# A change to a kernel

A Trainium2 kernel in raw Bass. Each change is traced through the code before it is run; then its result is given, and at the end why.

## The inputs

From the reference program:

~~~python
D_MODEL = 1024
BATCH = 1
SEQ = 512
DEPTH = 2
N_A = DEPTH // 2
N_B = DEPTH - N_A
H_A = 4
DK_A = D_MODEL // H_A
DV_A = 2 * DK_A
WIDTH_A = H_A * DV_A
CHUNK = 128
ROPE_BASE_A = 10000.0
H_B = 16
QK_NOPE = 128
QK_ROPE = 64
V_HEAD = 128
Q_LORA = 768
KV_LORA = 512
WIDTH_B = H_B * V_HEAD
Q_BLOCK = 128
ROPE_BASE_B = 10000.0
IN_A = H_A * DK_A * 2 + WIDTH_A + WIDTH_A
IN_B = Q_LORA + WIDTH_B
DEEPNORM_ALPHA = (2.0 * DEPTH) ** 0.25
DEEPNORM_BETA = (8.0 * DEPTH) ** -0.25
DEPTH_2 = 1
MIX_WIDTH = D_MODEL
POOL_WIDTH = MIX_WIDTH // 2
POOL_WINDOWS = (2, 4, 8, 16)
N_POOL_GROUPS = len(POOL_WINDOWS)
POOL_GROUP = POOL_WIDTH // N_POOL_GROUPS
NA_WIDTH = MIX_WIDTH - POOL_WIDTH
NA_HEAD_DIM = 64
NA_HEADS = NA_WIDTH // NA_HEAD_DIM
GRID_W = 64
WIN_ROWS = 8
WIN_COLS = 16
COL_BLOCK = 16
COL_BAND = 2 * WIN_COLS
N_COL_BLOCKS = GRID_W // COL_BLOCK
D_FF = 4 * D_MODEL
IN_WIDTH = POOL_WIDTH + 3 * NA_WIDTH
EPS = 1e-6
_drawn_inputs = setup_inputs
def setup_inputs(seed=0):
    out = dict(first_inputs(seed))
    for name, value in second_inputs(seed + 1).items():
        if name != "x":
            out[name + "_2"] = value
    return out
def setup_inputs(seed=0):
    import zlib
    import numpy as np
    out = dict(_drawn_inputs(seed))
    spreads = {}
    factors = {'b_q_norm': 8.0,
     'kv_norm': 8.0,
     'norm_mix_g_2': 4.723,
     'norm_mlp_g_2': 3.364,
     'final_g_2': 2.868}
    for name, (base, spread) in spreads.items():
        noise = np.random.default_rng([zlib.crc32(name.encode()), seed]).standard_normal(out[name].shape)
        drawn = base * np.exp(spread * noise) if base else spread * noise
        out[name] = __import__('jax').numpy.asarray(drawn.astype(out[name].dtype))
    for name, factor in factors.items():
        out[name] = (out[name] * factor).astype(out[name].dtype)
    return out
~~~

## The kernel

This version passes the check below. Parts that the changes do not touch are left out, as marked.

~~~python
from contextlib import ExitStack
import numpy as np
import concourse.bass as bass
from concourse import mybir
F32 = mybir.dt.float32
F32R = mybir.dt.float32r
BF16 = mybir.dt.bfloat16
ALU = mybir.AluOpType
ACT = mybir.ActivationFunctionType
AX = mybir.AxisListType.X
P = 128
SEQ = 512
DM = 1024
TT = SEQ // P
KX = DM // P
# ... lines 16 to 19 left out
HA, DKA, DVA = 4, 256, 512
VT = DVA // P
HB, NOPE, ROPE, VH = 16, 128, 64, 128
QLORA, KVLORA = 768, 512
KQ, KC = QLORA // P, KVLORA // P
PAIRS = HB // 2
SCALE_B = float(NOPE + ROPE) ** -0.5
# ... lines 27 to 33 left out
SCALE_N = float(DHN) ** -0.5
BAND_START = [min(max(j * BLK - 8, 0), GRID - BAND) for j in range(NBLK)]
BIAS_W = BAND + 16
DFF = 4 * DM
KF = DFF // P
# ... lines 39 to 44 stand in the diff
M0 = B0 + 5
BO = M0 + 3 * PAIRS
L0 = BO + 8
WO = L0 + 8
UP = WO + 4
DN = UP + 16
PANELS = DN + 16
APART = (B0, L0, UP)
# ... lines 53 to 61 left out
        self.eng, self.sem, self.n, self.i, self.per = eng, sem, 0, 0, 0
# ... lines 63 to 72 left out
def program(nc, t, out):
    with ExitStack() as ctx:
        def sb(name, shape, dt=F32, where=ctx):
            return where.enter_context(nc.sbuf_tensor(name, shape, dt))
# ... lines 77 to 79 left out
        def sem(name):
            return ctx.enter_context(nc.semaphore(name))
        bank = [ctx.enter_context(nc.psum_tensor(f"bank{i}", [P, 512], F32)) for i in range(8)]
# ... lines 83 to 95 left out
        xhi = sb("xhi", [P, KX, SEQ], F32R)
        xlo = sb("xlo", [P, KX, SEQ], F32R)
        xres = sb("xres", [P, TT, DM])
        grow = sb("grow", [P, DM])
        ident = sb("ident", [P, P])
# ... lines 101 to 124 left out
        with ExitStack() as h:
# ... lines 126 to 131 left out
            kr_hi = sb("kr_hi", [P, SEQ], F32R, h)
            kr_lo = sb("kr_lo", [P, 2, SEQ], F32R, h)
            rope_b = sb("rope_b", [P, 2, SEQ], F32, h)
            mask = sb("mask", [P, SEQ], F32, h)
            rtmp = grow[:, :].rearrange("p (a n) -> p a n", a=2)
# ... lines 137 to 145 stand in the diff
                qr = sb("qr", [P, 2, SEQ], F32R, g)
                kn_hi = sb("kn_hi", [P, 2, SEQ], F32R, g)
                kn_lo = sb("kn_lo", [P, 2, SEQ], F32R, g)
                vb_hi = sb("vb_hi", [P, TT, 2 * VH], F32R, g)
# ... lines 150 to 204 left out
        w_lo = sem("w_lo")
        f_hi = sem("f_hi")
        f_lo = sem("f_lo")
        half_done = sem("half_done")
        aux = {n: sem(f"ld_{n}") for n in ("x", "const", "decay", "kr", "rows", "rows2", "ropeb", "bias",
# ... lines 210 to 249 left out
        b_w = sem("b_w")
        b_wl = sem("b_wl")
# ... lines 252 to 259 left out
        b_clo = sem("b_clo")
        b_ql = sem("b_ql")
        b_qss = sem("b_qss")
        b_qms = sem("b_qms")
        b_qsd = sem("b_qsd")
        b_qrs = sem("b_qrs")
        b_qtok = sem("b_qtok")
        b_qtl = sem("b_qtl")
# ... lines 268 to 273 stand in the diff
        b_krlo = sem("b_krlo")
        m_q = sem("m_q")
        m_qr32 = sem("m_qr32")
        m_qhi = sem("m_qhi")
        m_qlo = sem("m_qlo")
# ... lines 279 to 336 left out
        def parts(p):
            if p in APART:
                return whi_a, wlo_a
            i = (p + sum(p > b for b in APART)) % 2
            return whi[i], wlo[i]
        def split_dots(pe, dst, a_hi, a_lo, b_hi, b_lo, start, stop):
            pe.matmul(dst, a_hi, b_hi, start=start, stop=False)
            pe.matmul(dst, a_hi, b_lo, start=False, stop=False)
            return pe.matmul(dst, a_lo, b_hi, start=False, stop=stop)
        block = ctx.enter_context(nc.Block())
        @block.sync
        def _(sp):
            def load(p, width=PAN, n=0):
                if p >= 2:
                    sp.wait_ge(w_lo, 2 * n + 2 * (p - 1))
                sp.dma_start(stage[p % 2][:, 0:width],
                             t["w"][bass.ds(n + p, 1), :, 0:width].rearrange("a p n -> (a p) n")
                             ).then_inc(landed[p % 2], 16)
            for c in range(4):
                r = slice(c * 512, (c + 1) * 512)
                sp.dma_start(stage[0][:, r], t["w"][0, :, r]).then_inc(first[c] if c < 3 else landed[0], 16)
            load(1)
            sp.dma_start(rope_a[:, :, :], t["rope_a"]).then_inc(aux["const"], 16)
            sp.dma_start(ident[:, :], t["ident"]).then_inc(aux["const"], 16)
            sp.dma_start(cols[:, :], t["cols"]).then_inc(aux["const"], 16)
# ... lines 362 to 368 stand in the diff
                    sp.dma_start(t["o_spill"][bass.ds(2 * pair + e, 1), :, :].rearrange("a p n -> (a p) n"),
                                 gt[:, e, :]).then_inc(m_st[e], 16)
            for j in range(6):
                load(M0 + j, PANEL if j % 3 == 0 else PAN)
            with sp.Fori(1, PAIRS // 2) as i:
                for s in range(2):
                    load(M0 + 3 * s, PANEL, 6 * i)
                    store(2 * i + (s - 2))
                    load(M0 + 3 * s + 1, PAN, 6 * i)
                    load(M0 + 3 * s + 2, PAN, 6 * i)
            load(BO)
            store(PAIRS - 2)
            load(BO + 1)
            sp.wait_ge(m_kv, 4 * PAIRS)
            for c4 in range(4):
                if c4 == 3:
                    load(BO + 2)
# ... lines 386 to 390 left out
            with sp.Fori(0, (L0 + 2 - BO) // 2) as i:
                for j in range(2):
                    load(BO + 3 + j, PAN, 2 * i)
            load(L0 + 5)
# ... lines 395 to 407 left out
            load(L0 + 6)
            load(L0 + 7)
            band(2)
            band(3)
            for p in range(WO, UP):
                load(p)
            with sp.Fori(0, (PANELS - UP) // 2) as i:
                for j in range(2):
                    load(UP + j, PAN, 2 * i)
# ... lines 417 to 423 left out
        def _(pool):
            def split_lo(p, width=PAN, n=0):
                for s in range(2):
                    pool.wait_ge(w_hi, 2 * n + (2 * p + s + 1))
                    r = slice(s * width // 2, (s + 1) * width // 2)
                    hi, lo = parts(p)
                    pool.tensor_tensor(lo[:, r], stage[p % 2][:, r], hi[:, r].bitcast(F32), ALU.subtract
                                       ).then_inc(w_lo, 1)
            for c in range(4):
                r = slice(c * 512, (c + 1) * 512)
                pool.wait_ge(f_hi, c + 1)
                pool.tensor_tensor(wlo[0][:, r], stage[0][:, r], whi[0][:, r].bitcast(F32), ALU.subtract
                                   ).then_inc(w_lo if c >= 2 else f_lo, 1)
            split_lo(1)
            with pool.Fori(1, AO // 2) as i:
                for j in range(2):
                    split_lo(j, PAN, 2 * i)
            split_lo(AO)
# ... lines 442 to 444 left out
                    pool.wait_ge(a_o, 4 * HA)
                pool.tensor_tensor(ar_lo[:, kk, :], oT[:, kk, :], ar_hi[:, kk, :].bitcast(F32), ALU.subtract
                                   ).then_inc(ar_l, 1)
            split_lo(AO + 1)
# ... lines 449 to 456 stand in the diff
            with pool.Fori(0, (L0 - BO) // 2) as i:
                for j in range(2):
                    split_lo(BO + j, PAN, 2 * i)
            for p in range(L0, L0 + 6):
                split_lo(p)
            def quarter(p, s):
                (hi, lo), r = parts(p), slice(s * PAN // 4, (s + 1) * PAN // 4)
                pool.wait_ge(w_hi, 2 * p + s // 2 + 1)
                last = pool.tensor_tensor(lo[:, r], stage[p % 2][:, r], hi[:, r].bitcast(F32), ALU.subtract)
                if s % 2:
                    last.then_inc(w_lo, 1)
# ... lines 468 to 488 left out
            split_lo(WO + 1)
            for p in range(WO + 2, UP + 1):
                split_lo(p)
            with pool.Fori(0, (PANELS - UP - 2) // 2) as i:
                for j in range(2):
                    split_lo(UP + 1 + j, PAN, 2 * i)
            split_lo(PANELS - 1)
        @block.tensor
        def _(pe):
            def panel(p, nk):
                return [w[:, 0:PANEL // nk * nk if nk == KQ else PAN].rearrange("p (k n) -> p k n", k=nk)
                        for w in parts(p)]
            def need(p, n, nk, k):
                if k in (0, nk // 2):
                    pe.wait_ge(w_lo, 2 * n + (2 * p + 1 + (k > 0)))
            def tiles(p, n, nk, parts, moving, lo, hi, before, signal):
                wh, wl = panel(p, nk)
                for m in range(lo, hi):
                    before(m)
                    for k in range(nk):
                        if m == lo:
                            need(p, n, nk, k)
                        c = slice(m * P, (m + 1) * P)
                        last = split_dots(pe, parts[m][:, :], wh[:, k, c], wl[:, k, c],
                                          moving[0][:, k, :], moving[1][:, k, :], k == 0, k == nk - 1)
                    last.then_inc(signal, 1)
            def token_tiles(p, n, nk, k0, dst, start, stop, before, signal):
                wh, wl = panel(p, nk)
                for q in range(TT):
                    before(q)
                    for k in range(nk):
                        if q == 0:
                            need(p, n, nk, k)
                        r = slice(q * P, (q + 1) * P)
                        last = split_dots(pe, dst(q), xhi[:, k0 + k, r], xlo[:, k0 + k, r],
                                          wh[:, k, :], wl[:, k, :], start and k == 0, stop and k == nk - 1)
                    if stop:
                        last.then_inc(signal, 1)
                if not stop:
                    last.then_inc(half_done, 1)
            def nothing(_):
                pass
            def turn_x(src, ready, count, q):
                pe.wait_ge(ready, count + q + 1)
                for k in range(KX):
                    last = pe.transpose(bank[2 * q + k // 4][:, k % 4 * P:k % 4 * P + P],
                                        src[:, q, k * P:(k + 1) * P], ident[:, :])
                    if k % 4 == 3:
                        last.then_inc(xt_t, 1)
            def first_product(src, ready, count, round_, p, signal, turned):
                def half(c, q, k0=0, k1=4):
                    wh, wl = panel(p + c, 4)
                    pe.wait_ge(xt_lo, KX * round_ + 2 * q + c + 1)
                    for k in range(k0, k1):
                        if q == 0:
                            need(p + c, 0, 4, k)
                        r = slice(q * P, (q + 1) * P)
                        last = split_dots(pe, bank[2 * q][:, :], xhi[:, 4 * c + k, r], xlo[:, 4 * c + k, r],
                                          wh[:, k, :], wl[:, k, :], c == 0 and k == 0, c == 1 and k == 3)
# ... lines 548 to 563 left out
                half(0, 3).then_inc(half_done, 1)
                half(1, 2, 2, 4).then_inc(signal, 1)
                half(1, 3).then_inc(signal, 1)
            def project_out(p0, nk, hi, lo, a0, free=None, turn=None, order=range(TT)):
                def half(n, j, first):
                    wh, wl = panel(p0 + j, 2)
                    for b in range(2):
# ... lines 571 to 573 left out
                        for q in order if first and b == 0 else range(TT):
                            if first and b == 0 and free:
                                free(q)
                            for c in range(2):
                                w = slice(c * 512, c * 512 + 512)
                                r = slice(q * P, (q + 1) * P)
                                last = split_dots(pe, bank[2 * q + c][:, :], hi[:, kk % 4, r], lo[:, kk % 4, r],
                                                  wh[:, b, w], wl[:, b, w], first and kk == 0, False)
                    last.then_inc(half_done, 1)
# ... lines 583 to 587 left out
                for q, j in LAST:
# ... lines 589 to 591 left out
                    wh, wl = panel(p, 2)
                    for kk, c in ((0, 0), (0, 1), (1, 0), (1, 1)) if q == 0 else ((0, 0), (1, 0), (0, 1), (1, 1)):
# ... lines 594 to 596 left out
                        w = slice(c * 512, c * 512 + 512)
                        r = slice(q * P, (q + 1) * P)
                        last = split_dots(pe, bank[2 * q + c][:, :], hi[:, 2 * j + kk, r], lo[:, 2 * j + kk, r],
                                          wh[:, kk, w], wl[:, kk, w], False, j == 1 and kk == 1)
                        if j == 1 and kk == 1:
                            last.then_inc(y_done, 1)
                    if (q, j) == (3, 0):
                        last.then_inc(half_done, 1)
            A, B, E, O = bank[0:4], bank[4:8], bank[0::2], bank[1::2]
# ... lines 606 to 608 left out
            def rest(h, n):
                token_tiles(A0 + 2, n, 4, 0, lambda q: A[q][:, :], True, False,
                            lambda q: pe.wait_ge(a_gt, 4 * h + (q + 1)), a_v)
                token_tiles(A0 + 3, n, 4, 4, lambda q: A[q][:, :], False, True, nothing, a_v)
                pe.wait_ge(a_qklo, 4 * h + 4)
                for kt in range(TT):
                    for d in range(2):
                        r = slice(kt * P, (kt + 1) * P)
                        last = split_dots(pe, B[kt][:, 0:SEQ - kt * P], qk_hi[:, 2 + d, r], qk_lo[:, 2 + d, r],
                                          qk_hi[:, d, kt * P:], qk_lo[:, d, kt * P:], d == 0, d == 1)
                    last.then_inc(a_s, 1)
                tiles(A0 + 4, n, KX, A, (xhi, xlo), 0, 2, lambda m: pe.wait_ge(a_vlo, 4 * h + (m + 1)), a_g)
                pe.wait_ge(a_vlo, 4 * h + 4)
                for q in range(TT):
                    pe.wait_ge(a_slo, 4 * h + (q + 1))
                    for kt in range(q + 1):
                        r = slice(KT_AT[kt] + (q - kt) * P, KT_AT[kt] + (q - kt + 1) * P)
                        last = split_dots(pe, B[q][:, :], s_hi[:, r], s_lo[:, r], v_hi[:, kt, :], v_lo[:, kt, :],
                                          kt == 0, kt == q)
                    last.then_inc(a_o, 1)
                tiles(A0 + 5, n, KX, A[2:], (xhi, xlo), 0, 2, nothing, a_g)
                pe.wait_ge(aux["const"], 48)
                pe.wait_ge(a_on, 4 * h + 4)
                for j in range(VT):
                    for q in range(TT):
                        last = pe.transpose(B[j][:, q * P:(q + 1) * P], work[:, q, j * P:(j + 1) * P], ident[:, :])
                    last.then_inc(a_t, 1)
            wh, wl = panel(A0, KX)
            for k in range(KX):
                c = k // 2
                f = [slice(m * P, (m + 1) * P) for m in range(2)]
                pe.wait_ge(f_hi, c + 1)
                pe.wait_ge(xt_hi, k + 1)
                for m in range(2):
                    pe.matmul(B[m][:, :], wh[:, k, f[m]], xhi[:, k, :], start=k == 0, stop=False)
                pe.wait_ge(xt_lo, k + 1)
                for m in range(2):
                    pe.matmul(B[m][:, :], wh[:, k, f[m]], xlo[:, k, :], start=False, stop=False)
                pe.wait_ge(w_lo if c >= 2 else f_lo, c - 1 if c >= 2 else c + 1)
                for m in range(2):
                    last = pe.matmul(B[m][:, :], wl[:, k, f[m]], xhi[:, k, :], start=False, stop=k == KX - 1)
                    if k == KX - 1:
                        last.then_inc(a_qk, 1)
            tiles(A0 + 1, 0, KX, B[2:], (xhi, xlo), 0, 2, nothing, a_qk)
            rest(0, 0)
            with pe.Fori(1, HA) as h:
                n = 6 * h
                tiles(A0, n, KX, B, (xhi, xlo), 0, 2, lambda m: pe.wait_ge(a_ot, 4 * h + (m + 1)), a_qk)
                tiles(A0 + 1, n, KX, B[2:], (xhi, xlo), 0, 2, lambda m: pe.wait_ge(a_ot, 4 * h + (m + 3)),
                      a_qk)
                rest(h, n)
# ... lines 660 to 662 left out
            first_product(xres, n_x, 0, 1, B0, b_c, 2)
            token_tiles(B0 + 2, 0, 4, 0, lambda q: O[q][:, :], True, False, nothing, b_ql)
            pe.wait_ge(b_ctok, TT)
            for j in range(KC):
                for q in range(TT):
# ... lines 668 to 689 stand in the diff
                for s in range(2):
                    n = 6 * it
                    p = M0 + 3 * s
                    def c(per, k):
# ... lines 694 to 699 left out
                    wh, wl = panel(p + 1, KC)
                    for q in range(TT):
                        for k in range(KC):
                            r = slice(q * P, (q + 1) * P)
                            last = split_dots(pe, bank[2 + q // 2][:, q % 2 * 256:q % 2 * 256 + 256],
                                              c_hi[:, k, r], c_lo[:, k, r], wh[:, k, 256:512], wl[:, k, 256:512],
# ... lines 706 to 708 left out
                    def score(e, q, i):
                        w = (q + 1) * P
                        r = slice(q * P, w)
# ... lines 712 to 721 left out
                    def turn(e, i):
# ... lines 723 to 728 left out
                        last = pe.transpose(dst[min(kt, 2)][:, at:at + P], prob[:, src:src + P], ident[:, :])
                        if i in (3, 6, 9):
                            last.then_inc(m_t, 1)
                    def attend(e, dst):
                        for kt in range(TT):
                            if kt < 3:
                                pe.wait_ge(m_ptlo, c(6, 3 * e + kt + 1))
                            r = slice(KT_AT[kt], KT_AT[kt] + SEQ - kt * P)
                            last = split_dots(pe, dst[:, kt * P:], vb_hi[:, kt, e * VH:(e + 1) * VH],
# ... lines 738 to 740 left out
                    def gate_product(m, i):
                        wh, wl = panel(p + 2, KX)
                        k, f = i // 3, slice(m * P, (m + 1) * P)
                        if m == 0 and i % 3 == 0:
                            need(p + 2, n, KX, k)
                        left, right = ((wh, xhi), (wh, xlo), (wl, xhi))[i % 3]
# ... lines 747 to 778 left out
            def mix(g):
# ... lines 780 to 785 left out
                split_dots(pe, bank[(2, 3, 0, 2)[g]][:, :], wp_hi[:, g, :], wp_lo[:, g, :], pool_hi[:, :], pool_lo[:, :],
                           True, True).then_inc(l_mix, 1)
            def feature(p, m, i, signal):
                k = i // 3
                wh, wl = panel(p, KX)
                if m == 0 and i % 3 == 0:
                    need(p, 0, KX, k)
                left, right = ((wh, xhi), (wh, xlo), (wl, xhi))[i % 3]
# ... lines 794 to 814 left out
            def mixed(kk, b):
                wh, wl = panel(WO + kk // 2, 2)
                q, c = b // 2, b % 2
                r, w = slice(q * P, (q + 1) * P), slice(c * 512, c * 512 + 512)
                hi, lo = (xhi, xlo) if kk < 4 else (cr_hi, cr_lo)
                return split_dots(pe, bank[b][:, :], hi[:, kk % 4, r], lo[:, kk % 4, r], wh[:, kk % 2, w],
                                  wl[:, kk % 2, w], kk == 0, kk == KX - 1)
# ... lines 822 to 907 left out
            for b in (0, 1, 2, 3, 4, 5, 6, 7):
                if b == 2:
# ... lines 910 to 912 left out
                    last.then_inc(half_done, 1)
# ... lines 914 to 918 left out
            last.then_inc(half_done, 1)
            for q, j in LAST:
# ... lines 921 to 929 left out
                if (q, j) == (3, 0):
                    last.then_inc(half_done, 1)
            for s in range(2):
                pe.wait_ge(xt_lo, 3 * KX + 4 * (s + 1))
                r = slice(256 * s, 256 * s + 256)
                for m in range(3):
# ... lines 936 to 938 left out
                    wh, wl = panel(UP + m // 2, KX)
# ... lines 940 to 955 left out
        def _(act):
            def split_hi(p, used=None, count=0, width=PAN, n=0):
                act.wait_ge(landed[p % 2], 8 * n + 16 * (p // 2 + 1))
                if used is not None:
                    act.wait_ge(used, count)
                for s in range(2):
                    r = slice(s * width // 2, (s + 1) * width // 2)
                    act.activation(parts(p)[0][:, r], stage[p % 2][:, r], ACT.Copy).then_inc(w_hi, 1)
            def copy(dst, src, signal, scale=1.0):
                act.activation(dst, src, ACT.Copy, scale=scale).then_inc(signal, 1)
            def first_tiles(src, hi, k0=0, count=4):
                for kk in range(k0, k0 + count):
                    copy(hi[:, kk, :], src[:, kk, :], ar_h)
            def project_out(p0, nk, src, hi, done, ready=None):
# ... lines 970 to 972 left out
                def half(j, n, k):
                    split_hi(p0 + j, half_done, n + (done + j - 1), PAN, n)
                    for b in range(2):
                        copy(hi[:, (2 * j + b) % 4, :], src[:, bass.ds(k + (2 * j + b), 1), :].rearrange(
# ... lines 977 to 980 left out
            def norms(y0, ln=None, rms=None, squares_to=None, scratch=None, round_=None, next_panel=None, done=0):
# ... lines 982 to 995 left out
                def transposed(q):
                    for c in range(2):
                        act.wait_ge(xt_t, KX * (round_ - 1) + 2 * q + c + 1)
                        copy(xhi[:, 4 * c:4 * c + 4, q * P:(q + 1) * P],
                             bank[2 * q + c][:, :].rearrange("p (k n) -> p k n", k=4), xt_hi)
                split_hi(next_panel)
                if ln is None:
# ... lines 1003 to 1007 left out
                    split_hi(next_panel + 1, half_done, done)
# ... lines 1009 to 1011 left out
                elif rms is None:
# ... lines 1013 to 1015 left out
                    split_hi(next_panel + 1, half_done, done)
# ... lines 1017 to 1021 left out
                else:
# ... lines 1023 to 1027 left out
                    split_hi(next_panel + 1, half_done, done)
# ... lines 1029 to 1038 left out
            for c in range(4):
                r = slice(c * 512, (c + 1) * 512)
                act.wait_ge(first[c] if c < 3 else landed[0], 16)
                copy(whi[0][:, r], stage[0][:, r], f_hi)
                act.wait_ge(xt_ld[c], 16)
                for k in (2 * c, 2 * c + 1):
                    copy(xhi[:, k, :], xt_view[:, k, :], xt_hi)
# ... lines 1046 to 1048 left out
            act.dma_start(xres[:, :, :], t["x"]).then_inc(aux["x"], 16)
            A, B, E, O = bank[0:4], bank[4:8], bank[0::2], bank[1::2]
            def head(h, last=False):
                n = 6 * h
                split_hi(A0 + 1, a_g, 4 * h + 4, PAN, n)
                act.wait_ge(a_dec, 4 * h + 4)
                act.dma_start(decay[:, :], t["decay"][bass.ds(h, 1), :, :].rearrange("a p n -> (a p) n")
                              ).then_inc(aux["decay"], 16)
                for m in range(4):
                    if m % 2 == 0:
                        split_hi(A0 + 2 + m // 2, a_qk, 4 * h + (m + 2), PAN, n)
                    act.wait_ge(a_q32, 4 * h + (m + 1))
                    copy(qk_hi[:, m, :], work[:, m % 2 * 2, :], a_qkhi)
                split_hi(A0 + 4, half_done, h + 1, PAN, n)
                for q in range(TT):
                    act.wait_ge(a_v, 4 * h + (q + 1))
                    copy(v_hi[:, q, :], A[q][:, :], a_vhi)
                split_hi(A0 + 5, a_v, 4 * h + 4, PAN, n)
                for kt in range(TT):
                    act.wait_ge(a_dec, 4 * h + (kt + 5))
                    copy(s_hi[:, KT_AT[kt]:KT_AT[kt] + SEQ - kt * P], work[:, kt, 0:SEQ - kt * P], a_shi)
# ... lines 1070 to 1074 left out
                split_hi(A0 + 6, a_g, 4 * h + 6, PAN, n)
# ... lines 1076 to 1087 left out
            def outputs(k):
                if k == HA * VT - 4:
                    act.wait_ge(a_ot, 4 * HA + 4)
                elif k == 4:
                    act.dma_start(rows[:, :, :], t["ln"][0]).then_inc(aux["rows"], 16)
                    split_hi(AO + 1, a_g, 4 * HA + 4)
            project_out(AO, HA * VT, oT, ar_hi, HA, outputs)
# ... lines 1095 to 1106 stand in the diff
                               ).then_inc(b_css, 1)
            act.wait_ge(b_cms, 1)
            act.activation(small[:, 1, 0:TT], small[:, 0, 0:TT], ACT.Sqrt).then_inc(b_csd, 1)
            act.wait_ge(b_crs, 1)
            for q in range(TT):
                copy(c_tok[:, q, :], E[q][:, :], b_ctok, small[:, 2, q:q + 1])
            split_hi(B0 + 3, b_c, TT)
# ... lines 1114 to 1120 stand in the diff
                               ).then_inc(b_qss, 1)
            split_hi(M0, b_ql, TT, PANEL)
            for q in range(TT):
                act.wait_ge(b_ql, TT + q + 1)
                act.activation(q_tok[:, q, 512:768], E[q][:, 0:256], ACT.Square, accum_out=small[:, 3, q:q + 1]
# ... lines 1126 to 1129 left out
                copy(q_tok[:, q, 0:512], O[q][:, :], b_qtok, small[:, 2, 4 + q:5 + q])
            for j in range(KQ):
                act.wait_ge(b_qt, j + 1)
                copy(ql_hi[:, j, :], bank[j][:, :], b_qhi, cols[:, COL_QG + j:COL_QG + j + 1])
            act.wait_ge(b_kr32, 1)
            copy(kr_hi[:, :], rtmp[:, 0, :], b_krhi)
            def pairs(it, last=False):
                for s in range(2):
                    n = 6 * it
                    p = M0 + 3 * s
                    def c(per, k):
                        return 2 * per * it + (per * s + k)
                    split_hi(p + 1, m_g, c(2, 2), PAN, n)
                    act.wait_ge(m_q, c(3, 2))
                    copy(qn_hi[:, 0, :], bank[4][:, :], m_qhi)
                    act.wait_ge(m_qr32, c(1, 1))
                    for e in range(2):
                        f = slice(ROPE * e, ROPE * e + ROPE)
                        copy(qr[f, e, :], rtmp[f, 0, :], m_qhi)
                    act.wait_ge(m_q, c(3, 3))
                    copy(qn_hi[:, 1, :], bank[5][:, :], m_qhi)
                    split_hi(p + 2, m_q, c(3, 3), PAN, n)
                    for m in range(2):
                        act.wait_ge(m_kv, c(4, m + 1))
                        copy(kn_hi[:, m, :], bank[m][:, :], m_kvhi)
                    for m in range(2):
                        act.wait_ge(m_kv, c(4, m + 3))
                        copy(vb_hi[:, 2 * m:2 * m + 2, :].rearrange("p t n -> p (t n)"), bank[2 + m][:, :], m_kvhi)
# ... lines 1158 to 1165 left out
                    def turned(e, b):
                        w = (512, 384, 384)[b]
                        act.wait_ge(m_t, c(6, 3 * e + b + 1))
                        copy(pt_hi[:, (0, 512, 896)[b]:(0, 512, 896)[b] + w], bank[1 + e + b][:, 0:w], m_pthi)
# ... lines 1170 to 1174 left out
                    split_hi(p + 3, m_kv, c(4, 4), PANEL, n)
# ... lines 1176 to 1190 left out
            def outputs_b(k):
                if k == 4:
                    split_hi(BO + 1, m_g, 2 * PAIRS + 2)
                    act.wait_ge(m_og, 2 * PAIRS + 2)
                    act.dma_start(rows2[:, :, :], t["ln"][1]).then_inc(aux["rows2"], 16)
                    act.dma_start(grow[:, :], t["grow"][0]).then_inc(aux["grow"], 16)
                    act.dma_start(bias[:, :, :, :], t["bias"]).then_inc(aux["bias"], 16)
                    act.dma_start(edge[:, :, :], t["edge"]).then_inc(aux["edge"], 16)
# ... lines 1199 to 1203 left out
            act.dma_start(grow[:, :], t["grow"][1]).then_inc(aux["grow"], 16)
            act.dma_start(wp[:, :, :], t["wp"]).then_inc(aux["wp"], 16)
            act.dma_start(mixT[:, 0:2, :], t["static"]).then_inc(aux["static"], 16)
            split_hi(L0 + 2, y_done, 4 * TT)
            act.wait_ge(aux["wp"], 16)
            for q in range(TT):
                act.wait_ge(l_v, q + 1)
                copy(v_tok[:, q, :], E[q][:, :], l_vt)
            act.wait_ge(half_done, HA + 17)
            copy(wp_hi[:, :, :], wp[:, :, :], l_w)
            split_hi(L0 + 3, l_v, TT)
            act.wait_ge(l_vt, TT)
            act.dma_start(t["v_spill"].rearrange("(t p) n -> p t n", p=P), v_tok[:, :, :]).then_inc(vst, 16)
            def static(b):
                act.wait_ge(aux["static"], 16)
                for e in range(2):
                    other = slice(DHN * (1 - e), DHN * (1 - e) + DHN)
                    for a in range(2):
                        copy(nz[b][other, 1 + 2 * a, e, :], mixT[other, a, :], l_mk)
            def band_hi(hp):
# ... lines 1224 to 1227 left out
                copy(nv_hi[:, b, :, :], nv[:, b, :, :], l_bhi)
            def padded(g):
                act.wait_ge(l_u, g + 1)
                copy(upad[g][:, PAD:PAD + SEQ], bank[(1, 3, 0, 1)[g]][:, :], l_up)
            def pooled_hi(g):
# ... lines 1233 to 1235 left out
                copy(pool_hi[:, :], win[:, 0, 0:SEQ], l_phi)
            def mixed(g):
                act.wait_ge(l_mk, 8)
                act.wait_ge(l_mix, g + 1)
                copy(mixT[:, g, :], bank[(2, 3, 0, 2)[g]][:, :], l_mo, cols[:, COL_PS + g:COL_PS + g + 1])
            def queries(hp):
                z = nz[hp % 2]
                act.wait_ge(l_q, 2 * hp + 1)
                for e in range(2):
                    f = slice(DHN * e, DHN * e + DHN)
                    copy(by_block(z[f, 0, e, :]), from_rows(bank[0][f, :]), l_qhi)
            def keys(hp):
                z = nz[hp % 2]
                act.wait_ge(l_q, 2 * hp + 2)
                for e in range(2):
                    f = slice(DHN * e, DHN * e + DHN)
                    copy(z[f, 2, e, :], bank[1][f, :], l_qhi, SCALE_N)
# ... lines 1253 to 1273 left out
            for i in range(NS + 3):
# ... lines 1275 to 1304 left out
                if i in (12, 13):
# ... lines 1306 to 1308 left out
                    act.activation(parts(WO)[0][:, r], stage[w][:, r], ACT.Copy).then_inc(w_hi, 1)
# ... lines 1310 to 1341 left out
            act.dma_start(grow[:, :], t["grow"][2]).then_inc(aux["grow"], 16)
# ... lines 1343 to 1381 left out
        def _(dve):
            own = Own(dve, dv)
            def lo_of(dst, src, hi, signal):
                dve.tensor_tensor(dst, src, hi.bitcast(F32), ALU.subtract).then_inc(signal, 1)
# ... lines 1386 to 1398 left out
            def norms(y0, ln=None, rms=None, gb=None, centred=None, result=None, round_=None):
# ... lines 1400 to 1434 left out
                def transposed(q):
                    for c in range(2):
                        dve.wait_ge(xt_hi, KX * round_ + 2 * q + c + 1)
                        lo_of(xlo[:, 4 * c:4 * c + 4, q * P:(q + 1) * P],
                              bank[2 * q + c][:, :].rearrange("p (k n) -> p k n", k=4),
                              xhi[:, 4 * c:4 * c + 4, q * P:(q + 1) * P], xt_lo)
# ... lines 1441 to 1504 left out
            for k in range(KX):
                dve.wait_ge(xt_hi, k + 1)
                lo_of(xlo[:, k, :], xt_view[:, k, :], xhi[:, k, :], xt_lo)
            A, B, E, O = bank[0:4], bank[4:8], bank[0::2], bank[1::2]
            dve.wait_ge(aux["const"], 48)
            cos, sin = rope_a[:, 0, :], rope_a[:, 1, :]
            with dve.Fori(0, HA) as h:
                own.enter(h, 17)
                for a in range(2):
# ... lines 1514 to 1524 left out
                    for m in range(2):
                        dve.wait_ge(a_qkhi, 4 * h + (2 * a + m + 1))
                        lo_of(qk_lo[:, 2 * a + m, :], work[:, 2 * m, :], qk_hi[:, 2 * a + m, :], a_qklo)
                for q in range(TT):
                    dve.wait_ge(a_vhi, 4 * h + (q + 1))
                    lo_of(v_lo[:, q, :], A[q][:, :], v_hi[:, q, :], a_vlo)
                dve.wait_ge(aux["decay"], 16 * h + 16)
# ... lines 1532 to 1536 left out
                for kt in range(TT):
                    w = SEQ - kt * P
                    dve.wait_ge(a_shi, 4 * h + (kt + 1))
                    lo_of(s_lo[:, KT_AT[kt]:KT_AT[kt] + w], work[:, kt, 0:w], s_hi[:, KT_AT[kt]:KT_AT[kt] + w], a_slo)
# ... lines 1541 to 1571 left out
                gated(2)
                gated(3)
            own.leave(HA)
            project_out(HA * VT, oT, ar_hi, ar_lo, 0)
            dve.wait_ge(aux["rows"], 16)
# ... lines 1577 to 1583 stand in the diff
            dve.wait_ge(b_csd, 1)
            dve.reciprocal(small[:, 2, 0:TT], small[:, 1, 0:TT]).then_inc(b_crs, 1)
            dve.wait_ge(aux["ropeb"], 16)
            def rotate(src, signal):
                own.mark(dve.tensor_tensor(rtmp[:, 0, :], src, rope_b[:, 0, :], ALU.mult))
                for g in range(4):
                    a, b = 32 * g, 32 * (g ^ 1)
                    own.mark(dve.tensor_tensor(rtmp[b:b + 32, 1, :], src[a:a + 32, :], rope_b[a:a + 32, 1, :],
                                               ALU.mult))
                own.settle()
                dve.tensor_tensor(rtmp[:, 0, :], rtmp[:, 0, :], rtmp[:, 1, :], ALU.add).then_inc(signal, 1)
            for j in range(KC):
                dve.wait_ge(b_chi, j + 1)
                lo_scaled(c_lo[:, j, :], E[j][:, :], cols[:, COL_CG + j:COL_CG + j + 1], c_hi[:, j, :], b_clo)
            for q in range(TT):
                dve.wait_ge(b_qss, TT + q + 1)
                own.mark(dve.tensor_tensor(small[:, 0, 4 + q:5 + q], small[:, 3, 4 + q:5 + q], small[:, 3, q:q + 1],
                                           ALU.add))
# ... lines 1602 to 1607 stand in the diff
                dve.tensor_scalar(q_tok[:, q, 512:768], E[q][:, 0:256], small[:, 2, 4 + q:5 + q], None, ALU.mult
                                  ).then_inc(b_qtl, 1)
            for j in range(KQ):
                dve.wait_ge(b_qhi, j + 1)
# ... lines 1612 to 1615 left out
            for e in range(2):
                f, other = (slice(ROPE * x, ROPE * x + ROPE) for x in (e, 1 - e))
                lo_of(kr_lo[f, e, :], rtmp[f, 0, :], kr_hi[f, :], b_krlo)
                dve.memset(kr_lo[other, e, :].bitcast(F32), 0.0).then_inc(b_krlo, 1)
            dve.wait_ge(b_krlo, 4)
            def pairs(it, last=False):
                for s in range(2):
# ... lines 1623 to 1627 left out
                    lo_of(qn_lo[:, 0, :], bank[4][:, :], qn_hi[:, 0, :], m_qlo)
                    for e in range(2):
                        f, other = (slice(ROPE * x, ROPE * x + ROPE) for x in (e, 1 - e))
                        dve.wait_ge(m_qhi, c(4, e + 2))
                        lo_of(qr[other, e, :], rtmp[f, 0, :], qr[f, e, :], m_qlo)
                    dve.wait_ge(m_qhi, c(4, 4))
                    lo_of(qn_lo[:, 1, :], bank[5][:, :], qn_hi[:, 1, :], m_qlo)
                    for m in range(2):
                        dve.wait_ge(m_kvhi, c(4, m + 1))
                        lo_of(kn_lo[:, m, :], bank[m][:, :], kn_hi[:, m, :], m_kvlo)
                    for m in range(2):
                        dve.wait_ge(m_kvhi, c(4, m + 3))
                        lo_of(vb_lo[:, 2 * m:2 * m + 2, :].rearrange("p t n -> p (t n)"), bank[2 + m][:, :],
# ... lines 1641 to 1657 left out
                    def turned(e, b):
                        r = slice((0, 512, 896)[b], (512, 896, 1280)[b])
                        dve.wait_ge(m_pthi, c(6, 3 * e + b + 1))
                        lo_of(pt_lo[:, r], bank[1 + e + b][:, 0:r.stop - r.start], pt_hi[:, r], m_ptlo)
# ... lines 1662 to 1689 left out
            dve.wait_ge(aux["rows2"], 16)
            dve.wait_ge(aux["grow"], 16)
            norms(TT, ln=1, rms=0, gb=rows2, centred=h_tok, result=h_tok, round_=2)
            dve.wait_ge(l_w, 1)
            lo_of(wp_lo[:, :, :], wp[:, :, :], wp_hi[:, :, :], l_wl)
# ... lines 1695 to 1698 left out
            dve.wait_ge(aux["edge"], 16)
# ... lines 1700 to 1723 left out
            def pooled_lo(g):
                dve.wait_ge(l_phi, g + 1)
                lo_of(pool_lo[:, :], win[:, 0, 0:SEQ], pool_hi[:, :], l_plo)
            def queries(hp):
                z = nz[hp % 2]
                for e in range(2):
                    f, other = (slice(DHN * x, DHN * x + DHN) for x in (e, 1 - e))
                    dve.wait_ge(l_qhi, 4 * hp + e + 1)
                    lo_of(by_block(z[other, 0, e, :]), from_rows(bank[0][f, :]), by_block(z[f, 0, e, :]), l_qlo)
                    dve.tensor_copy(z[f, 1, e, :], z[f, 0, e, :].bitcast(F32)).then_inc(l_dup, 1)
            def keys(hp):
                z = nz[hp % 2]
                for e in range(2):
                    f, other = (slice(DHN * x, DHN * x + DHN) for x in (e, 1 - e))
# ... lines 1738 to 1747 left out
            def turned(m):
# ... lines 1749 to 1751 left out
                lo_of(npt_lo[:, m % 2, :], bank[6 + m % 2][:, :], npt_hi[:, m % 2, :], e_tlo)
            def mixed_lo(kk):
                dve.wait_ge(ar_h, HA * VT + HB + kk + 1)
                lo, hi = ((xlo, xhi) if kk < 4 else (cr_lo, cr_hi))
                lo_of(lo[:, kk % 4, :], mixed_in[kk], hi[:, kk % 4, :], ar_l)
# ... lines 1757 to 1763 left out
            dve.wait_ge(aux["bias"], 16)
# ... lines 1765 to 1806 left out
            dve.wait_ge(aux["grow"], 32)
# ... lines 1808 to 1821 left out
            dve.wait_ge(aux["grow"], 48)
            def gather(q, c):
                w = slice(c * 512, (c + 1) * 512)
# ... lines 1825 to 1848 left out
def panels(w, nk, width):
    k, n = w.shape
    x = w.reshape(k // (nk * P), nk, P, n // width, width).transpose(3, 0, 2, 1, 4)
    return x.reshape(-1, P, nk * width)
def kernel(**inputs):
    import concourse.bacc as bacc
    from concourse.bass_utils import run_bass_kernel_spmd
    f = {k: np.asarray(v) for k, v in inputs.items()}
    a_in, b_in, n_in = f["a_w_in"][0], f["b_w_in"][0], f["w_in_2"][0]
    groups = []
    for h in range(HA):
        q, k = a_in[:, h * DKA:(h + 1) * DKA], a_in[:, (HA + h) * DKA:(HA + h + 1) * DKA]
        v = a_in[:, 2 * HA * DKA + h * DVA:2 * HA * DKA + (h + 1) * DVA]
# ... lines 1862 to 1869 stand in the diff
        a, b = 2 * n, 2 * n + 1
        groups += [panels(np.concatenate([uq[:, a, :NOPE], uq[:, b, :NOPE], uq[:, a, NOPE:], uq[:, b, NOPE:]], 1),
                          KQ, 384),
                   panels(np.concatenate([up[:, a, :NOPE], up[:, b, :NOPE], up[:, a, NOPE:], up[:, b, NOPE:]], 1),
                          KC, 512),
                   panels(b_in[:, QLORA + n * 256:QLORA + (n + 1) * 256], KX, 256)]
    groups += [panels(f["b_w_out"][0], 2, DM)]
    groups += [panels(n_in[:, 1536:2048], 4, 512), panels(n_in[:, :256], KX, 256)]
    groups += [panels(np.concatenate([n_in[:, a + P * n:a + P * n + P] for a in (512, 1024)], 1), KX, 256)
               for n in range(HN // 2)]
    groups += [panels(n_in[:, 256:512], KX, 256)]
    rows = f["w_out_2"][0].reshape(KX, P, DM)[[0, 1, 4, 5, 6, 7, 2, 3]].reshape(DM, DM)
    groups += [panels(rows, 2, DM), panels(f["w_up_2"][0], KX, 256), panels(f["w_down_2"][0], 2, DM)]
    w = np.zeros((PANELS, P, PANEL), np.float32)
# ... lines 1884 to 1888 left out
    def column(v):
        return v.reshape(-1, P).T
    x = f["x"].reshape(SEQ, DM)
    a = {"w": w, "x": x.reshape(TT, P, DM).transpose(1, 0, 2), "xT": x.T.reshape(KX, P, SEQ).transpose(1, 0, 2)}
    a["cols"] = np.concatenate([column(f["kv_norm"]), column(f["b_q_norm"][0]), column(f["pool_scale_2"][0])], 1)
# ... lines 1894 to 1901 stand in the diff
    for r in range(ROWS):
        for c in range(BLK):
            strip[r, c] = rpb[:, 7 - r:7 - r + ROWS, 15 - c:15 - c + BIAS_W]
    a["bias"] = strip.reshape(P, HN, ROWS, BIAS_W)
    def angles(half):
        inv = np.float32(10000.0) ** (-np.arange(half, dtype=np.float32) / np.float32(half))
        return (inv[:, None] * np.arange(SEQ, dtype=np.float32)[None, :]).astype(np.float64)
    ang = angles(DKA // 2)
    a["rope_a"] = np.stack([np.cos(ang), np.sin(ang)], 1)
    ang = np.tile(angles(ROPE // 2), (4, 1))
    sign = np.where(np.arange(P) % ROPE < ROPE // 2, 1.0, -1.0)[:, None]
    a["rope_b"] = np.stack([np.cos(ang), np.sin(ang) * sign], 1)
    dist = np.arange(SEQ)[None, :] - np.arange(P)[:, None]
    log_gamma = np.log1p(-np.exp2(-5.0 - np.arange(HA)))
    a["decay"] = np.where(dist >= 0, np.exp(np.maximum(dist, 0)[None] * log_gamma[:, None, None]), 0.0) * DKA ** -0.5
    a["ident"] = np.eye(P)
    a["mask"] = np.where(np.arange(SEQ)[None, :] - 3 * P > np.arange(P)[:, None], MASKED, 0.0)
    col = np.arange(GRID)
    c0 = np.clip(col - 8, 0, GRID - BLK)[:, None]
    inside = (col[None, :] >= c0) & (col[None, :] < c0 + BLK)
    allowed = np.tile(np.where(inside, 0.0, MASKED), (1, ROWS))
    column_of = np.repeat(np.eye(GRID).reshape(GRID, NBLK, 1, BLK), ROWS, 2).reshape(GRID, SEQ)
    a["static"] = np.tile(np.stack([column_of, allowed], 1), (2, 1, 1))
    tok = np.arange(SEQ)
    edge = np.zeros((4, 2 * PAD))
    for g, wd in enumerate(WINDOWS):
        count = np.clip(tok - wd // 2 + wd, 0, SEQ) - np.clip(tok - wd // 2, 0, SEQ)
        ratio = wd / count
        edge[g] = np.concatenate([ratio[:PAD], ratio[-PAD:]])
    a["edge"] = np.broadcast_to(edge, (P, 4, 2 * PAD))
    nc = bacc.Bacc("TRN2", target_bir_lowering=False, num_devices=1, dynamic_dma_scratch_size=128)
    arrays, t = {}, {}
    for name, v in a.items():
        v = np.ascontiguousarray(v, dtype=np.float32)
# ... lines 1936 to 1942 left out
    return r.results[0]["out_0"].reshape(1, SEQ, DM)
~~~

## The check

Each version is built for the chip and then run in the instruction-level simulator with its race detector on. The run must end, and the outputs must be finite and agree with the reference within bounds. A version can fail by a data race, a semaphore race, a deadlock, NaN or inf, wrong values, a read of memory that it has not written, or a refusal by the build. The simulator fills memory that was never written with NaN and refuses most reads of bytes that still belong to an earlier tile.

## Change 1, to the kernel above

~~~diff
--- before.py
+++ after.py
@@ -39,6 +39,8 @@
 PAD = 8
 PANEL = 2304
 PAN = 2048
+QK_REST = 320
+PAN_R = (KX - 1) * QK_REST
 A0 = 0
 AO = A0 + 6 * HA
 B0 = AO + 8
@@ -137,9 +139,10 @@
             with ExitStack() as g:
                 c_tok = sb("c_tok", [P, TT, KVLORA], F32, g)
                 q_tok = sb("q_tok", [P, TT, QLORA], F32, g)
-                wkr = sb("wkr", [P, KX, P], F32, g)
-                wkr_hi = sb("wkr_hi", [P, KX, P], F32R, g)
-                wkr_lo = sb("wkr_lo", [P, KX, P], F32R, g)
+                k_tok = sb("k_tok", [P, TT, P], F32, g)
+                wkr = sb("wkr", [P, QK_REST], F32, g)
+                wkr_hi = sb("wkr_hi", [P, QK_REST], F32R, g)
+                wkr_lo = sb("wkr_lo", [P, QK_REST], F32R, g)
             with ExitStack() as g:
                 qn_hi = sb("qn_hi", [P, 2, SEQ], F32R, g)
                 qn_lo = sb("qn_lo", [P, 2, SEQ], F32R, g)
@@ -268,6 +271,7 @@
         b_qt = sem("b_qt")
         b_qhi = sem("b_qhi")
         b_qlo = sem("b_qlo")
+        b_ktok = sem("b_ktok")
         b_kr = sem("b_kr")
         b_kr32 = sem("b_kr32")
         b_krhi = sem("b_krhi")
@@ -362,7 +366,7 @@
             with sp.Fori(0, (M0 - 3) // 2) as i:
                 for j in range(2):
                     load(2 + j, PAN, 2 * i)
-            load(M0 - 1)
+            load(M0 - 1, PAN_R)
             def store(pair):
                 for e in range(2):
                     sp.wait_ge(m_og, 2 * pair + (e + 3))
@@ -449,8 +453,9 @@
             with pool.Fori(0, (B0 - AO - 2) // 2) as i:
                 for j in range(2):
                     split_lo(AO + 2 + j, PAN, 2 * i)
-            for p in range(B0, M0):
+            for p in range(B0, M0 - 1):
                 split_lo(p)
+            split_lo(M0 - 1, PAN_R)
             with pool.Fori(0, PAIRS // 2) as i:
                 for j in range(6):
                     split_lo(M0 + j, PANEL if j % 3 == 0 else PAN, 6 * i)
@@ -668,22 +673,32 @@
                     last = pe.transpose(E[j][:, q * P:(q + 1) * P], c_tok[:, q, j * P:(j + 1) * P], ident[:, :])
                 last.then_inc(b_ct, 1)
             token_tiles(B0 + 3, 0, 4, 4, lambda q: O[q][:, :], False, True, nothing, b_ql)
-            token_tiles(B0 + 4, 0, KX, 0, lambda q: E[q][:, 0:256], True, True,
-                        lambda q: pe.wait_ge(b_clo, q + 1), b_ql)
+            for q in range(TT):
+                pe.wait_ge(b_clo, q + 1)
+                r = slice(q * P, (q + 1) * P)
+                for k in range(KX):
+                    if q == 0 and k in (0, 3):
+                        pe.wait_ge(w_lo, 2 * (M0 - 1) + 1 + (k > 0))
+                    if q == 0 and k == KX - 1:
+                        pe.wait_ge(b_wl, 1)
+                    wh, wl = ([w[:, k * QK_REST:(k + 1) * QK_REST] for w in parts(M0 - 1)] if k < KX - 1 else
+                              [wkr_hi[:, :], wkr_lo[:, :]])
+                    last = split_dots(pe, E[q][:, 0:QK_REST], xhi[:, k, r], xlo[:, k, r], wh, wl, k == 0, k == KX - 1)
+                last.then_inc(b_ql, 1)
             pe.wait_ge(b_qtok, 3)
             pe.wait_ge(b_qtl, 3)
+            pe.wait_ge(b_ktok, 2 * 3)
             for q in range(TT):
                 if q == TT - 1:
                     pe.wait_ge(b_qtok, TT)
                     pe.wait_ge(b_qtl, TT)
+                    pe.wait_ge(b_ktok, 2 * TT)
                 for j in range(KQ):
                     last = pe.transpose(bank[j][:, q * P:(q + 1) * P], q_tok[:, q, j * P:(j + 1) * P], ident[:, :])
                     if q == TT - 1:
                         last.then_inc(b_qt, 1)
-            pe.wait_ge(b_wl, 1)
-            for k in range(KX):
-                last = split_dots(pe, bank[7][:, :], wkr_hi[:, k, :], wkr_lo[:, k, :], xhi[:, k, :], xlo[:, k, :],
-                                  k == 0, k == KX - 1)
+            for q in range(TT):
+                last = pe.transpose(bank[7][:, q * P:(q + 1) * P], k_tok[:, q, :], ident[:, :])
             last.then_inc(b_kr, 1)
             pe.wait_ge(b_qlo, KQ)
             with pe.Fori(0, PAIRS // 2) as it:
@@ -1095,12 +1110,12 @@
             norms(0, ln=0, scratch=gate[:, :, :].rearrange("p (t a) n -> p t (a n)", a=2), round_=1, next_panel=B0,
                   done=HA + 7)
             act.wait_ge(n_x, TT)
-            act.dma_start(wkr[:, :, :], t["wkr"]).then_inc(aux["kr"], 16)
+            act.dma_start(wkr[:, :], t["wkr"]).then_inc(aux["kr"], 16)
             act.dma_start(mask[:, :], t["mask"]).then_inc(aux["kr"], 16)
             act.dma_start(rope_b[:, :, :], t["rope_b"]).then_inc(aux["ropeb"], 16)
             split_hi(B0 + 2, y_done, 2 * TT)
             act.wait_ge(aux["kr"], 32)
-            copy(wkr_hi[:, :, :], wkr[:, :, :], b_w)
+            copy(wkr_hi[:, :], wkr[:, :], b_w)
             for q in range(TT):
                 act.wait_ge(b_c, q + 1)
                 act.activation(c_tok[:, q, :], E[q][:, :], ACT.Square, accum_out=small[:, 3, q:q + 1]
@@ -1114,7 +1129,7 @@
             for j in range(KC):
                 act.wait_ge(b_ct, j + 1)
                 copy(c_hi[:, j, :], E[j][:, :], b_chi, cols[:, COL_CG + j:COL_CG + j + 1])
-            split_hi(B0 + 4, half_done, HA + 9)
+            split_hi(B0 + 4, half_done, HA + 9, PAN_R)
             for q in range(TT):
                 act.wait_ge(b_ql, q + 1)
                 act.activation(q_tok[:, q, 0:512], O[q][:, :], ACT.Square, accum_out=small[:, 3, 4 + q:5 + q]
@@ -1577,7 +1592,7 @@
             dve.wait_ge(aux["x"], 16)
             norms(0, ln=0, gb=rows, centred=oT[:, 0:8, :].rearrange("p (t a) n -> p t (a n)", a=2), round_=1)
             dve.wait_ge(b_w, 1)
-            lo_of(wkr_lo[:, :, :], wkr[:, :, :], wkr_hi[:, :, :], b_wl)
+            lo_of(wkr_lo[:, :], wkr[:, :], wkr_hi[:, :], b_wl)
             dve.wait_ge(b_css, TT)
             dve.tensor_scalar(small[:, 0, 0:TT], small[:, 3, 0:TT], 1.0 / KVLORA, RMS_EPS, ALU.mult, ALU.add
                               ).then_inc(b_cms, 1)
@@ -1602,6 +1617,8 @@
                 own.settle()
                 dve.tensor_scalar(small[:, 0, 4 + q:5 + q], small[:, 0, 4 + q:5 + q], 1.0 / QLORA, RMS_EPS, ALU.mult,
                                   ALU.add).then_inc(b_qms, 1)
+                for e in range(2):
+                    dve.tensor_copy(k_tok[:, q, e * ROPE:(e + 1) * ROPE], E[q][:, 256:QK_REST]).then_inc(b_ktok, 1)
                 dve.wait_ge(b_qsd, q + 1)
                 dve.reciprocal(small[:, 2, 4 + q:5 + q], small[:, 1, 4 + q:5 + q]).then_inc(b_qrs, 1)
                 dve.wait_ge(b_qrs, q + 1)
@@ -1862,8 +1879,10 @@
         g = a_in[:, 2 * HA * DKA + HA * DVA + h * DVA:2 * HA * DKA + HA * DVA + (h + 1) * DVA]
         groups += [panels(q, KX, 256), panels(k, KX, 256), panels(v, 4, 512), panels(g, KX, 256)]
     groups += [panels(f["a_w_out"][0], 2, DM)]
+    rest = np.concatenate([b_in[:, 512:QLORA], f["kv_w_down"][:, KVLORA:]], 1)
+    rest = rest.reshape(KX, P, QK_REST).transpose(1, 0, 2)
     groups += [panels(f["kv_w_down"][:, :KVLORA], 4, 512), panels(b_in[:, :512], 4, 512),
-               panels(b_in[:, 512:QLORA], KX, 256)]
+               rest[:, 0:KX - 1, :].reshape(1, P, PAN_R)]
     uq = f["b_w_uq"][0].reshape(QLORA, HB, NOPE + ROPE)
     up = f["kv_w_up"].reshape(KVLORA, HB, NOPE + VH)
     for n in range(PAIRS):
@@ -1894,8 +1913,7 @@
     a["ln"] = np.broadcast_to(np.stack([f["ln_g"], f["ln_b"]], 1)[:, None], (2, P, 2, DM))
     a["grow"] = np.broadcast_to(np.stack([f["norm_mix_g_2"][0], f["norm_mlp_g_2"][0], f["final_g_2"]])[:, None],
                                 (3, P, DM))
-    kr = f["kv_w_down"][:, KVLORA:]
-    a["wkr"] = np.concatenate([kr, kr], 1).reshape(KX, P, P).transpose(1, 0, 2)
+    a["wkr"] = rest[:, KX - 1, :]
     a["wp"] = f["w_pool_2"][0].transpose(1, 0, 2)
     rpb = np.pad(f["rpb_2"][0], ((0, 0), (0, 0), (16, 16)))
     strip = np.zeros((ROWS, BLK, HN, ROWS, BIAS_W), np.float32)
~~~

### Trace

1. Hunks in order.
 - Constants: QK_REST = 320, PAN_R = 7*320 = 2240.
 - SBUF: new `k_tok`; `wkr`, `wkr_hi`, `wkr_lo` shrink to [P, 320].
 - Semaphore `b_ktok` added.
 - Sync queue: `load(M0 - 1, PAN_R)`.
 - Pool: panel M0-1 split at width PAN_R.
 - PE: the last B0 panel becomes a hand-written loop into `E[q][:, 0:320]` (banks 0, 2, 4, 6). `b_ktok` waits appear, and four transposes of `k_tok` into bank 7 replace eight products.
 - ACT: `wkr` DMA and copy in two dimensions; `split_hi(B0 + 4, ..., PAN_R)`.
 - DVE: `wkr_lo` in two dimensions; two copies per q from `E[q][:, 256:320]` into `k_tok`.
 - Host: `rest` built, panel replaced, `wkr` taken from k = 7.

2. Panel numbers. AO = 24, B0 = 32, M0 = 37, so M0-1 = B0+4 = 36. In `parts(36)`, i = (36 + 1) % 2 = 1; the stage is 36 % 2 = 0. Are those tensors 2240 wide? M0 = 37 uses i = 0 and stage 1 at PANEL = 2304. M0+3 = 40 uses i = (40+1) % 2 = 1 and stage 0 at 2304. Both parities therefore hold 2304 columns, and 2240 fits.

3. Load and split. The Fori gives 17 trips of 2, panels 2 to 35; then 36 loads after w_lo >= 2*35 = 70, so panel 34 has left stage 0. ACT's `split_hi(B0 + 4, half_done, HA + 9, PAN_R)` puts the width in the fourth position, matching `(p, used, count, width, n)`. Halves are 0:1120 and 1120:2240. Pool waits w_hi >= 73 and 74 and covers the same halves; each panel still adds two to w_lo, so no later count shifts.

4. Does PE read a column before its low half exists? k = 0, 1, 2 cover 0:960, inside half one, waited as w_lo >= 73. k = 3 covers 960:1280 and crosses 1120; its wait is w_lo >= 74, placed at k = 3 rather than the 4 that `need` would use. k = 6 ends at 2240. k = 7 takes `wkr_hi`/`wkr_lo` after `b_wl >= 1`. DVE raises b_wl only after waiting b_w, so both halves are ready. These waits occur only at q = 0, which is enough because PE's stream is in order.

5. Can the earlier `b_wl` wait block? DVE issues the `wkr_lo` subtraction before its `b_css` wait, hence before any `c_lo`. PE already waited `b_clo >= 1`, raised later on that same DVE stream. No cycle arises.

6. PSUM in the product. 320 fp32 is 1280 bytes, within one 2 KiB bank. Old content of `E[q]` is c: ACT reads it into `c_hi`, DVE then reads it for `c_lo` after b_chi, and PE waits b_clo >= q+1. Each group starts at k = 0 and stops at k = 7, with one group per bank. `last.then_inc(b_ql, 1)` yields four more after the B0+3 panel's four, total 8, as ACT's `TT + q + 1` expects. Neither form raises half_done.

7. The DVE copies and bank conflicts. At q, DVE has waited `b_qss >= TT+q+1`, which ACT raises on completing its Square of `E[q]`; that Square waited for PE's b_ql. Could another engine be in bank 2q? ACT's next Square reads `E[q+1]` and its printed copy reads `O[q]`; PE is in a later E bank. The transposes into banks 0..5 wait b_qtok >= 3, b_qtl >= 3 and b_ktok >= 6, covering E0..E2 and O0..O2. So DVE's new reads of banks 0, 2 and 4 are complete. Bank 6 (E3) is not a target there. ACT lines 1126 to 1129 are left out.

8. Is b_ktok sound as a semaphore? Only DVE raises it, twice per q: 2, 4, 6, 8. DVE is strict FIFO by the Trainium skill's TensorE page, so 6 means q = 0..2 are copied. PE waits 6 and then 8 at q = 3. DVE reaches 8 without needing any transpose: its q loop needs b_qss and b_qsd, both from ACT on products already issued. It does not hang.

9. Bank 7 is O[3]. ACT's reads of it end by b_qtok = TT, which PE waited before its q = 3 transposes, so the later k_tok transposes are safe. Every `k_tok[:, q, :]` is [128, 128], both 64-column halves written (0:64 and 64:128), so no NaN remains. The transpose puts features on partitions and tokens q*128.. in columns: kr in rows 0:64 and again in 64:128, as the removed concatenated product gave. b_kr is raised on the last of four transposes, which finish in program order.

10. Did removing the old block lose a wait? Only `b_wl` went with it, and it moved upward. Operands are fp32 in, fp32 out and fp32 ident, the same form used for q_tok. DVE reading PSUM and writing SBUF is permitted.

11. SBUF placement. Before: 8192 + 12288 + 3*4096 = 32768 bytes in the scope. After: 8192 + 12288 + 2048 + 3*1280 = 26368, so space shrinks. If offsets run in declaration order, k_tok is 20480:22528, wkr 22528:23808, wkr_hi to 25088, wkr_lo to 26368. Earlier tenants: the only DMA there, wkr after n_x, lands inside old wkr's range, and the other writes come no earlier than the old ones there.
 Later tenants: qn, qr and kn still lie over c_tok and q_tok; vb_hi (20480:24576) now covers k_tok and wkr. ACT writes vb_hi only after m_kv, which PE raises after the k_tok transposes and after b_wl. vb_lo follows m_kvhi. Reuse is ordered. Other declarations in lines 150 onward are left out.

12. Host. `rest` is (1024, 256+64) reshaped to (8, 128, 320) and transposed to (128, 8, 320). The first seven k flatten to (1, 128, 2240), column k*320 + n, exactly PE's slicing; k = 7 becomes wkr [128, 320]. Panel count stays one, so PANELS holds. Filling `w` at lines 1884 to 1888 is left out, but groups of widths 2048 and 2304 already coexist. Columns 0:256 are q's tail, as Square and q_tl read; 256:320 are kr.

13. One semaphore more is added; the full number cannot be formed from the printed lines, against 256 in hardware. Weighing: no fault survives. The riskiest new access is DVE's read of `E[q][:, 256:QK_REST]` against the transposes reusing banks 0, 2 and 4, closed by `pe.wait_ge(b_ktok, 2 * 3)`. Next is the straddling k = 3 slice, closed by `k in (0, 3)`. The expected result is a clean run with correct values.

Verdict before the run: it passes the check (chance of passing: 91 in 100).

### Result

The version passed the check.

## Why change 1 passed

A near version failed with a data race:

~~~text
PsumBankConflict: PSUM bank conflict (core 0): Activation READ(bank0) and the earlier DVE READ(bank0) both use PSUM bank 0, partitions 0-31, and nothing orders them: the earlier instruction is DVE instruction #268 and engine Activation is only synchronized with DVE instructions through #263.
Prior Instruction I-6733 : DVE TensorCopy out=[dt.float32@k_tok_set+64:[[512, 128], [1, 64]]] in=[dt.float32@bank0_set+256:[[512, 128], [1, 64]]]  update:S[b_ktok]++1
[cut]
~~~

From that version to this one:

~~~diff
--- before.py
+++ after.py
@@ -1612,7 +1612,4 @@
                 lo_scaled(c_lo[:, j, :], E[j][:, :], cols[:, COL_CG + j:COL_CG + j + 1], c_hi[:, j, :], b_clo)
             for q in range(TT):
-                dve.wait_ge(b_ql, TT + q + 1)
-                for e in range(2):
-                    dve.tensor_copy(k_tok[:, q, e * ROPE:(e + 1) * ROPE], E[q][:, 256:QK_REST]).then_inc(b_ktok, 1)
                 dve.wait_ge(b_qss, TT + q + 1)
                 own.mark(dve.tensor_tensor(small[:, 0, 4 + q:5 + q], small[:, 3, 4 + q:5 + q], small[:, 3, q:q + 1],
@@ -1621,4 +1618,6 @@
                 dve.tensor_scalar(small[:, 0, 4 + q:5 + q], small[:, 0, 4 + q:5 + q], 1.0 / QLORA, RMS_EPS, ALU.mult,
                                   ALU.add).then_inc(b_qms, 1)
+                for e in range(2):
+                    dve.tensor_copy(k_tok[:, q, e * ROPE:(e + 1) * ROPE], E[q][:, 256:QK_REST]).then_inc(b_ktok, 1)
                 dve.wait_ge(b_qsd, q + 1)
                 dve.reciprocal(small[:, 2, 4 + q:5 + q], small[:, 1, 4 + q:5 + q]).then_inc(b_qrs, 1)
~~~

The easiest place to break was DVE reading `E[q][:, 256:QK_REST]` while ACT's Square reads `E[q][:, 0:256]`. The columns differ, but both lie in one PSUM bank, bank 0 at q = 0.

The rule comes from the message, which faults two unordered reads of bank 0, partitions 0-31. The Trainium skill's PSUM page agrees: two different engines in one bank and quadrant collide, reads against reads included, even at disjoint columns.

The near version waited only `dve.wait_ge(b_ql, TT + q + 1)`. That proves PE has finished and leaves ACT's Square, which waits on the same `b_ql` value, free to run beside the copies. The prior instruction is I-6733, the second copy of q = 0. The ACT partner is likely that Square, since the message is cut.

Here the copies follow `dve.wait_ge(b_qss, TT + q + 1)`, which counts that Square. After the Squares, ACT's next printed read of banks 0, 2 and 4 fills `ql_hi`, after `b_qt`. PE raises `b_qt` only after `pe.wait_ge(b_ktok, 2 * TT)`, so all eight copies come first. The same `b_ktok` waits keep PE's transposes off banks still being copied.

On a chip. No chip run of this version is shown, and a pass in the simulator leaves that open.

The trace in hindsight. The forecast was right. Step 7 decided it: it placed the copies behind `b_qss` and asked which engine could still be in bank 2q.

Step 13 ranks the PE transposes as the riskiest partner; the near version's run broke against an ACT read instead, which step 7 had already closed.

Step 7 rests on a left-out line: the increment after the Square of `E[q]` is not printed. The wait value `TT + q + 1`, and the printed increment on the Square of `O[q]`, support it. The pass settles, for the simulator, the other left-out lines noted in steps 7, 11 and 12 and the semaphore total left open in step 13.

To carry over. When a change adds a second engine's read of a PSUM bank, check that it is ordered against the other engine's read of that bank and quadrant, and not only after the matmul that filled it, even where the columns are disjoint.
